# A change to a kernel

A Trainium2 kernel in Tile for eight cores. Each change is traced through the code before it is run; then its result is given, and at the end why.

## The inputs

From the reference program:

~~~python
D_MODEL = 1024
BATCH = 1
SEQ = 4096
DEPTH = 1
CHUNK = 64
N_MIXERS = 4
GROUP_WIDTH = D_MODEL // N_MIXERS
HEAD_DIM = 64
N_HEADS = GROUP_WIDTH // HEAD_DIM
RWKV_W_LORA = 64
RWKV_A_LORA = 64
RWKV_GN_EPS = 64e-5
POOL_WINDOWS = (2, 4, 8, 16)
POOL_GROUP = GROUP_WIDTH // len(POOL_WINDOWS)
MLSTM_CONV = 4
ROPE_BASE = 10000.0
D_PLE = 256
LN_EPS = 1e-5
HEAD_NORM_EPS = 1e-6
DEEPNORM_ALPHA = (2.0 * DEPTH) ** 0.25
DEEPNORM_BETA = (8.0 * DEPTH) ** -0.25
RWKV_SHIFT_COLS = 3 * GROUP_WIDTH + RWKV_W_LORA + RWKV_A_LORA
COL_SIZES = (RWKV_SHIFT_COLS, GROUP_WIDTH,
             GROUP_WIDTH, GROUP_WIDTH,
             2 * GROUP_WIDTH, GROUP_WIDTH, N_HEADS, N_HEADS,
             GROUP_WIDTH, GROUP_WIDTH,
             GROUP_WIDTH, GROUP_WIDTH, GROUP_WIDTH, GROUP_WIDTH)
N_COLS = sum(COL_SIZES)
kernel_name = "hymba_style_rwkv7_pool_mlstm_retnet_deepnorm"
_first_inputs = setup_float32
_narrow_inputs = setup_float32
~~~

## The kernel

This version passes the check below. Parts that the changes do not touch are left out, as marked.

~~~python
import math
import ml_dtypes
import numpy as np
from concourse import bass, mybir
from concourse.libnrt import PhysicalAddress, get_dma_mask_from_physical, logical_to_physical_core_id
F32 = mybir.dt.float32
BF = mybir.dt.bfloat16
ACTF = mybir.ActivationFunctionType
ALU = mybir.AluOpType
AX = mybir.AxisListType
NPBF = ml_dtypes.bfloat16
NCORE = 8
S_LOC = 512
L = 64
NC_ = 8
ALPHA = 2.0 ** 0.25
LN32 = math.log(32.0)
C0 = 0.5 * math.exp(-0.5)
SEQAX = ("core_a", "core_b", "hbm")
O_RW, O_RWG, O_PLU, O_PLG, O_QK, O_MV, O_MO, O_MG = 0, 896, 1152, 1408, 1664, 2176, 2440, 2696
O_RQ, O_RK, O_RV, O_RG = 2952, 3208, 3464, 3720
def input_shard_spec():
    return {"p": (None, None, SEQAX, None)}
def _consts():
    P = 128
    idx = np.arange(P)
    hd = idx // 64
    same = (hd[:, None] == hd[None, :]).astype(np.float32)
    ident = np.eye(P, dtype=np.float32)
    cols = {}
    cols["ident"] = ident
    cols["jm"] = same / 64.0
    cols["jo"] = same
    cols["cm"] = ident - same / 64.0
    perm = np.zeros((P, P), np.float32)
    perm[idx ^ 1, idx] = 1.0
# ... lines 37 to 78 left out
    tri = (idx[:, None] <= idx[None, :]).astype(np.float32)
    cf = np.concatenate([ident, tri, np.ones((P, P), np.float32)], 1)
    pos = np.arange(4096, dtype=np.float64)
    inv = 10000.0 ** (-np.arange(0, 64, 2) / 64.0)
# ... lines 83 to 101 left out
    for c in range(NCORE):
        for ii in range(8):
            for p in range(2):
                if ii < c:
                    pc[c, :, ii * 2 + p] = g[2 * p + hd] ** (512.0 * (c - ii))
            pc[c, :, 16 + ii:48:8] = 0.0 if ii < c else -1e30
            pc[c, :, 48 + ii:80:8] = 1.0 if ii < c else 0.0
            pc[c, :, 80 + ii:112:8] = 0.0 if ii == 0 else 1.0
        pc[c, :, 112] = 0.0 if c == 0 else 1.0
        for p in range(2):
            w = win[2 * p + hd]
            pc[c, :, 113 + p] = 1.0 / w
            for tt in range(16):
                pc[c, :, 116 + p * 16 + tt] = w / np.minimum(tt + 1, w) if c == 0 else 1.0
    return off, cb, cf, rot.reshape(NCORE * P, 8 * 512).astype(NPBF), pc.reshape(NCORE * P, 160)
def kernel(tc, ins, outs):
    nc = tc.nc
    out = outs[0]
    off, cb_np, cf_np, rot_np, pc_np = _consts()
    cb_d = nc.inline_tensor(cb_np, name="cb")
    cf_d = nc.inline_tensor(cf_np, name="cf")
    rot_d = nc.inline_tensor(rot_np, name="rot")
    pc_d = nc.inline_tensor(pc_np, name="pcs")
    pid = nc.partition_id()
    V, A, G, T, SY = nc.vector, nc.scalar, nc.gpsimd, nc.tensor, nc.sync
    from contextlib import ExitStack
    ctx = ExitStack()
    cst = ctx.enter_context(tc.sbuf_pool(name="cst", bufs=1))
    wp = ctx.enter_context(tc.sbuf_pool(name="wp", bufs=3))
    wk = ctx.enter_context(tc.sbuf_pool(name="wk", bufs=1))
    tmp = ctx.enter_context(tc.sbuf_pool(name="tmp", bufs=2))
    ps = ctx.enter_context(tc.psum_pool(name="ps", bufs=4))
    alt = [0]
    def pst(dt=F32, tag="p"):
        if tag == "c":
            alt[0] ^= 1
            tag = "rn"[alt[0]]
        if tag == "f":
            alt[0] ^= 1
            tag = "pr"[alt[0]]
        n = 512 if dt == F32 else 1024
        return ps.tile([128, n], dt, name="ps_" + tag, tag=tag, bufs=2)
    stream = ["r"]
    FB, BB = {"r": 3, "g": 3}, {"r": 6, "g": 6, "p": 3}
    def fb(name, w=512):
        st_ = stream[0]
        return tmp.tile([128, 528], F32, name=name, tag="f" + st_, bufs=FB[st_])[:, 0:w]
    def bt_(name, w=512):
        st_ = stream[0]
        return tmp.tile([128, 516], BF, name=name, tag="b" + st_, bufs=BB[st_])[:, 0:w]
    def wkt(shape, dt, name, tag=None):
        return wk.tile(shape, dt, name=name, tag=tag or name)
    def xload(b, eng):
        t = tmp.tile([128, 1024], BF, name=f"xt{b}", tag="xt", bufs=4)
        eng.dma_start(out=t[:], in_=ins["x"][0, bass.ds(pid * 512 + b * 128, 128), :])
        return t
    cb = cst.tile([128, cb_np.shape[1]], BF, name="cbt")
    A.dma_start(out=cb[:, 0:128], in_=cb_d[:, 0:128])
    xts = [xload(b, SY) for b in range(4)]
    xh = tmp.tile([128, 1024], BF, name="xh", tag="xh", bufs=1)[0:16, :]
    SY.dma_start(out=xh[:], in_=ins["x"][0, bass.ds(((pid + 7) % 8) * 512 + 496, 16), :])
    pcs = cst.tile([128, 160], F32, name="pcst")
    A.dma_start(out=pcs[:], in_=pc_d[bass.ds(pid * 128, 128), :])
    win = ins["w_in"][0].rearrange("(k p) c -> p k c", p=128)
    def wload(src, c0, n, eng, name):
        big = n > 264
        t = wp.tile([128, 8, 512 if big else 264], BF, name="w_" + name, tag="w" if big else "ws", bufs=3 if big else 2)
        eng.dma_start(out=t[:, :, :n], in_=src[:, :, c0:c0 + n])
        return t
    wB = wload(win, 512, 384, SY, "B")
    wA = wload(win, 0, 512, SY, "A")
    SY.dma_start(out=cb[:, 128:], in_=cb_d[:, 128:])
    prow = cst.tile([48, 128], BF, name="prow")
    prows = [("rw_mu", 7), ("rw_w0", 2), ("rw_a0", 2), ("rw_kk", 2), ("rw_ka", 2), ("rw_rk", 2),
             ("rw_ln_w", 2), ("rw_ln_b", 2), ("pl_scale", 2), ("ml_ln_w", 2)]
    G.memset(prow[:], 0.0)
    po, r0 = {}, 0
    for nm, n in prows:
        G.dma_start(out=prow[r0:r0 + n, :], in_=ins[nm][0].rearrange("(r c) -> r c", c=128))
        po[nm] = r0
        r0 += n
    G.dma_start(out=prow[r0:r0 + 16, :], in_=ins["ml_conv"][0].rearrange("k (r c) -> (k r) c", c=128))
    po["conv"] = r0
    lora = cst.tile([128, 256], BF, name="lora")
    SY.dma_start(out=lora[0:64, :], in_=ins["rw_w2"][0])
    SY.dma_start(out=lora[64:128, :], in_=ins["rw_a2"][0])
    wC = wload(win, O_QK, 512, SY, "C")
    wD = wload(win, O_MV, 264, SY, "D")
    gb = cst.tile([128, 8], BF, name="gb")
    SY.dma_start(out=gb[:, 0:4], in_=ins["ml_ib"][0].partition_broadcast(128))
    SY.dma_start(out=gb[:, 4:8], in_=ins["ml_fb"][0].partition_broadcast(128))
    cf = cst.tile([128, 384], F32, name="cft")
    SY.dma_start(out=cf[:], in_=cf_d[:, :])
    wE = wload(win, O_RV, 256, SY, "E")
    rot = cst.tile([128, 8, 512], BF, name="rott")
    SY.dma_start(out=rot[:], in_=rot_d[bass.ds(pid * 128, 128), :].rearrange("p (a b) -> p a b", a=8))
    wF = wload(win, O_RQ, 512, SY, "F")
    plw = cst.tile([128, 2, 128], BF, name="plw")
    G.memset(plw[:], 0.0)
    for gi in range(4):
        o = (gi % 2) * 64
        SY.dma_start(out=plw[o:o + 64, gi // 2, o:o + 64], in_=ins["pl_w"][0, gi])
    def C(nm, a=0, b=None):
        o, n = off[nm]
        return cb[:, o + a:o + (n if b is None else b)]
    ident = C("ident")
    nf = pcs[:, 112:113]
    xT = cst.tile([128, 8, 528], BF, name="xT")
    ph = pst(BF)
    for k in range(8):
        T.transpose(ph[:, k * 16:k * 16 + 16], xh[:, k * 128:k * 128 + 128], ident[0:16, 0:16])
    V.tensor_scalar(xT[:, :, 0:16], ph[:, 0:128].rearrange("p (k c) -> p k c", k=8), nf, None, op0=ALU.mult)
    for b in range(4):
        pt = pst(BF)
        for k in range(8):
            T.transpose(pt[:, k * 128:k * 128 + 128], xts[b][:, k * 128:k * 128 + 128], ident)
        src = pt[:, :].rearrange("p (k c) -> p k c", k=8)
        dst = xT[:, :, 16 + b * 128:16 + b * 128 + 128]
        if b % 2 == 0:
            V.tensor_copy(dst, src)
        else:
            A.copy(dst, src)
    pp_ = pst(BF)
    T.transpose(pp_[:, 0:48], prow[:, :], ident[0:48, 0:48])
    pr = cst.tile([128, 48], F32, name="pr")
    V.tensor_copy(pr[:], pp_[:, 0:48])
    def PR(nm, i=0, n=1):
        return pr[:, po[nm] + i:po[nm] + i + n]
    dp = cst.tile([128, 32], F32, name="dp")
    V.tensor_scalar(dp[:, 0:7], PR("rw_mu", 0, 7), -1.0, 1.0, op0=ALU.mult, op1=ALU.add)
    V.tensor_scalar(dp[:, 7:9], PR("rw_w0", 0, 2), 0.5, None, op0=ALU.mult)
    V.tensor_scalar(dp[:, 9:11], PR("rw_a0", 0, 2), 0.5, None, op0=ALU.mult)
    V.tensor_scalar(dp[:, 11:13], PR("rw_ka", 0, 2), 0.5, None, op0=ALU.mult)
    V.tensor_scalar(dp[:, 13:15], PR("rw_ka", 0, 2), -0.5, 1.0, op0=ALU.mult, op1=ALU.add)
    V.tensor_scalar(dp[:, 15:17], PR("rw_kk", 0, 2), -1.0, None, op0=ALU.mult)
    V.memset(dp[:, 17:18], -LN32)
    for i, e in enumerate([1e-6, 4e-6, 64e-5, 4e-5]):
        V.memset(dp[:, 18 + i:19 + i], e)
    jrk = cst.tile([128, 2, 128], BF, name="jrk")
    for p in range(2):
        V.tensor_scalar(jrk[:, p, :], C("jo"), PR("rw_rk", p), None, op0=ALU.mult)
    fill = ["p"]
    def proj(w, c0, m=128):
        t = pst(tag=fill[0])
        for k in range(8):
            T.matmul(t[:m, :], lhsT=w[:, k, c0:c0 + m], rhs=xT[:, k, 16:528], start=(k == 0), stop=(k == 7))
        return t
    def halo(items):
        t = pst()
        for i, (w, c0) in enumerate(items):
            for k in range(8):
                T.matmul(t[:, i * 16:i * 16 + 16], lhsT=w[:, k, c0:c0 + 128], rhs=xT[:, k, 0:16],
                         start=(k == 0), stop=(k == 7))
        return t
    items = [(wA, 0), (wA, 128), (wA, 256), (wA, 384), (wB, 0), (wB, 128), (wB, 256)]
    hz = halo(items)
    tm0 = cst.tile([128, 7], F32, name="tm0")
    V.tensor_tensor(tm0[:].unsqueeze(2), hz[:, 0:112].rearrange("p (a b) -> p a b", a=7)[:, :, 15:16],
                    PR("rw_mu", 0, 7).unsqueeze(2), op=ALU.mult)
    zl = wk.tile([128, 8, 512], BF, name="zl")
    for j in [6, 2, 3, 0, 1, 4, 5]:
        z = proj(*items[j])
        tm = bt_("tm")
        V.tensor_copy(tm[:, 0:1], tm0[:, j:j + 1])
        A.activation(tm[:, 1:512], z[:, 0:511], ACTF.Identity, scale=PR("rw_mu", j))
        V.scalar_tensor_tensor(zl[:, j, :], z[:, :], dp[:, j:j + 1], tm, op0=ALU.mult, op1=ALU.add)
    twl = bt_("twl")[0:64, :]
    A.activation(twl[:], zl[0:64, 6, :], ACTF.Tanh)
    Ep = [wk.tile([128, 8, 65], BF, name=f"Ep{p}", tag=f"GS{p}") for p in range(2)]
    Em = [wk.tile([128, 512], BF, name=f"Em{p}", tag=f"YL{p}") for p in range(2)]
    BK = [wk.tile([128, 8, 3, 64], BF, name=f"BK{p}") for p in range(2)]
    AR = [wk.tile([128, 8, 2, 64], BF, name=f"AR{p}") for p in range(2)]
    bon = [wk.tile([128, 512], BF, name=f"bon{p}") for p in range(2)]
    Dsw = wk.tile([128, 2, 8], F32, name="Dsw")
    def c8(ap):
        return ap.rearrange("p (c t) -> p c t", c=8)
    tws = [[wk.tile([128, 512], F32, name=f"tw{p}{i}", tag=f"PB{p}{i}") for i in range(2)] for p in range(2)]
    for p in range(2):
        r_, k_, v_ = zl[:, p, :], zl[:, 2 + p, :], zl[:, 4 + p, :]
        uw = pst(tag="c")
        T.matmul(uw[:, :], lhsT=lora[0:64, p * 128:p * 128 + 128], rhs=twl[:, :], start=True, stop=True)
        ua = pst(tag="c")
        T.matmul(ua[:, :], lhsT=lora[64:128, p * 128:p * 128 + 128], rhs=zl[64:128, 6, :], start=True, stop=True)
        tw = tws[p][0]
        A.activation(tw[:], uw[:, :], ACTF.Tanh, bias=dp[:, 7 + p:8 + p], scale=0.5)
        ta = tws[p][1]
        A.activation(ta[:], ua[:, :], ACTF.Tanh, bias=dp[:, 9 + p:10 + p], scale=0.5)
    for p in range(2):
        r_, k_, v_ = zl[:, p, :], zl[:, 2 + p, :], zl[:, 4 + p, :]
        tw, ta = tws[p]
        tw1 = fb("tw1")
        V.tensor_scalar(tw1[:], tw[:], 1.0, None, op0=ALU.add)
        sc = fb("scn")
        V.tensor_tensor_scan(sc[:], C("reset"), tw1[:], 0.0, op0=ALU.mult, op1=ALU.add)
        G.memset(Ep[p][:, :, 0:1], 1.0)
        A.activation(Ep[p][:, :, 1:65], c8(sc[:]), ACTF.Exp, scale=-C0)
        A.activation(Em[p][:], sc[:], ACTF.Exp, scale=C0)
        V.tensor_copy(Dsw[0:64, p, :].unsqueeze(2), Ep[p][64:128, :, 64:65])
        V.tensor_copy(Dsw[64:128, p, :].unsqueeze(2), Ep[p][0:64, :, 64:65])
        na = bt_("na", 512)
        V.tensor_scalar(na[:], ta[:], -0.5, -0.5, op0=ALU.mult, op1=ALU.add)
        kg = bt_("kg", 512)
        V.tensor_scalar(kg[:], ta[:], dp[:, 11 + p:12 + p], dp[:, 13 + p:14 + p], op0=ALU.mult, op1=ALU.add)
        kp = bt_("kp", 512)
        V.tensor_tensor(kp[:], k_, kg[:], op=ALU.mult)
        sq = bt_("sq", 512)
        A.activation(sq[:], k_, ACTF.Square, scale=PR("rw_kk", p))
        ss = pst(tag="c")
        T.matmul(ss[:, :], lhsT=C("jo"), rhs=sq[:], start=True, stop=True)
        rn = fb("rn")
        V.tensor_scalar(rn, ss[:, :], 1e-24, None, op0=ALU.max)
# ... lines 313 to 327 left out
    SC_ = [wk.tile([128, 2080], BF, name=f"SC{p}")[:, 0:2048].rearrange("p (h c t) -> p h c t", h=2, c=8) for p in range(2)]
    SC = [[SC_[p][:, h] for h in range(2)] for p in range(2)]
    ZV = [[wk.tile([128, 8, 128], BF, name=f"ZV{p}{h}") for h in range(2)] for p in range(2)]
    BT_ = [wk.tile([128, 2, 8, 64], BF, name=f"BT{p}") for p in range(2)]
    BT = [[BT_[p][:, h] for h in range(2)] for p in range(2)]
    W_ = [wk.tile([128, 8, 128], BF, name=f"W{p}") for p in range(2)]
    PBt = [[wk.tile([128, 8, 128], BF, name=f"PB{p}{i}") for i in range(2)] for p in range(2)]
    QBt = [[wk.tile([128, 8, 128], BF, name=f"QB{p}{i}") for i in range(2)] for p in range(2)]
    RB = [[wk.tile([128, 8, 64], BF, name=f"RB{p}{i}") for i in range(2)] for p in range(2)]
    XX = [wk.tile([128, 9, 128], BF, name=f"XX{p}") for p in range(2)]
    HS = [slice(0, 64), slice(64, 128)]
    VC = [slice(0, 64), slice(64, 128)]
    KC = [slice(64, 128), slice(0, 64)]
# ... lines 341 to 348 left out
    flip = [0]
    def evac(dst, src):
        flip[0] += 1
        if flip[0] % 4:
            A.copy(dst, src)
        else:
            V.tensor_copy(dst, src)
    for p in range(2):
        for h in range(2):
# ... lines 358 to 375 left out
            for c in range(8):
                T.transpose(tv8[ks, c, :], zl[hs, 4 + p, c * 64:c * 64 + 64], ident[hs, hs])
            evac(ZV[p][h][ks, :, VC[h]], tv8[ks])
            ta_ = pst(BF, "c")
            ta8 = ta_[:, 0:512].rearrange("p (c t) -> p c t", c=8)
            for c in range(8):
                T.transpose(ta8[hs, c, :], AR[p][hs, c, 0, :], ident[hs, hs])
            evac(W_[p][hs, :, KC[h]], ta8[hs])
            tb = pst(BF, "c")
            tb8 = tb[:, 0:512].rearrange("p (c t) -> p c t", c=8)
            for c in range(8):
                T.transpose(tb8[:, c, :], BK[p][hs, c, h:h + 2, :], ident[hs, hs])
            evac(BT[p][h], tb8)
            t = pst(tag="c")
# ... lines 390 to 416 left out
    TT = [RB[p][1] for p in range(2)]
    MB = [wk.tile([128, 8, 128], BF, name=f"MB{p}", tag=f"PB{p}1") for p in range(2)]
    NN = [wk.tile([128, 8, 128], BF, name=f"NN{p}", tag=f"PB{p}0") for p in range(2)]
# ... lines 420 to 431 left out
            t = pst(tag="c")
            t8 = c8(t[:, :])
            for c in range(8):
                T.matmul(t8[ks, c, :], lhsT=ZV[p][h][hs, c, KC[h]], rhs=BT[p][h][hs, c, :], start=True, stop=True)
            V.tensor_tensor(MB[p][ks, :, ks], t8[ks], C("i64")[ks].unsqueeze(1).to_broadcast([64, 8, 64]), op=ALU.add)
        t = pst(tag="c")
        t8 = c8(t[:, :])
        for h in range(2):
            ks = HS[1 - h]
            for c in range(8):
                T.matmul(t8[ks, c, :], lhsT=BT[p][h][:, c, :], rhs=ZV[p][h][:, c, VC[h]], start=True, stop=True)
            V.tensor_tensor(NN[p][ks, :, VC[h]], t8[ks], Dsw[ks, p, :].unsqueeze(2).to_broadcast([64, 8, 64]), op=ALU.mult)
    for c in range(8):
        for p in range(2):
            t = pst(tag="c")
            T.matmul(t[:, 0:128], lhsT=MB[p][:, c, :], rhs=XX[p][:, c, :], start=True, stop=True)
            V.scalar_tensor_tensor(XX[p][:, c + 1, :], t[:, 0:128], Dsw[:, p, c:c + 1], NN[p][:, c, :], op0=ALU.mult, op1=ALU.add)
    PAY2 = wk.tile([128, 2, 192], BF, name="PAY2")
    G.memset(PAY2[:], 0.0)
    for p in range(2):
        for h in range(2):
            ks = HS[1 - h]
            t = pst(BF, "c")
            T.transpose(t[ks, 0:64], XX[p][ks, 8, KC[h]], ident[ks, ks])
            V.tensor_copy(PAY2[ks, p, ks], t[ks, 0:64])
            V.tensor_copy(PAY2[ks, p, 128:192], XX[p][ks, 8, VC[h]])
    RCV2 = cst.tile([128, 8, 384], BF, name="RCV2")
    groups = [list(range(8))]
    with tc.collective(replica_groups=groups, shared_outs=[RCV2[:]], sems=1, stream="x2") as cc:
        inc = cc.remote_dma_broadcast_einops(RCV2[:], PAY2[:].rearrange("p a b -> p (a b)"), remote_sem=cc.sems[0], repeat="R p f -> S p R f")
        cc.wait_inc(cc.sems[0], inc, acquire=[RCV2[:]])
    YR_ = [wk.tile([128, 2, 512], BF, name=f"YR{p}", tag=f"QB{p}0") for p in range(2)]
    YR = [[YR_[p][:, h] for h in range(2)] for p in range(2)]
    YL = [wk.tile([128, 512], BF, name=f"YL{p}") for p in range(2)]
    GS = [wk.tile([128, 8, 65], BF, name=f"GS{p}")[:].rearrange("p a b -> p (a b)")[:, 0:512] for p in range(2)]
    for p in range(2):
        for h in range(2):
            hs, ks = HS[h], HS[1 - h]
            t = pst(tag="c")
            t8 = c8(t[:, :])
            T.matmul(t8, lhsT=C("sha" if h == 0 else "shb"), rhs=AR[p][:, :, 1, :], start=True, stop=False, skip_group_check=True)
            for c in range(8):
                T.matmul(t8[:, c, :], lhsT=ZV[p][h][:, c, :], rhs=SC[p][h][:, c, 64:128], start=False, stop=(c == 7), skip_group_check=True)
            evac(YR[p][h], t[:, :])
            t = pst(tag="c")
            for c in range(8):
                T.matmul(t[:, c * 64:c * 64 + 64], lhsT=XX[p][ks, c, :], rhs=YR[p][h][ks, c * 64:c * 64 + 64], start=True, stop=True)
            V.tensor_tensor(YL[p][hs, :], t[hs, :], YR[p][h][hs, :], op=ALU.add)
            evac(GS[p][ks, :], t[ks, :])
    stream[0] = "g"
    hq = halo([(wC, 0), (wC, 128), (wC, 256), (wC, 384)])
    cq = wk.tile([128, 4, 512], BF, name="cq")
    for j in [2, 3, 0, 1]:
        zq = bt_("zq", 515)
        z = proj(wC, j * 128)
        V.tensor_copy(zq[:, 0:3], hq[:, j * 16 + 13:j * 16 + 16])
        A.copy(zq[:, 3:515], z[:, :])
        acc = None
        for tap in range(4):
            w_ap = pr[:, po["conv"] + tap * 4 + j:po["conv"] + tap * 4 + j + 1]
            src = zq[:, tap:tap + 512]
            nw = fb("cacc")
            if acc is None:
                A.activation(nw[:], src, ACTF.Identity, scale=w_ap)
            else:
                V.scalar_tensor_tensor(nw[:], src, w_ap, acc[:], op0=ALU.mult, op1=ALU.add)
            acc = nw
        th = bt_("th", 512)
        A.activation(th[:], acc[:], ACTF.Tanh, scale=0.5)
        V.scalar_tensor_tensor(cq[:, j, :], th[:], 1.0, acc[:], op0=ALU.add, op1=ALU.mult)
    rv = wk.tile([128, 4, 256], BF, name="rv")
    VL = wk.tile([128, 4, 4, 128], BF, name="VL")
    G.memset(VL[:], 1.0)
    gt = wk.tile([128, 4, 8], F32, name="gt")
    for b in range(4):
        t = pst()
        for k in range(8):
            T.matmul(t[:, 0:256], lhsT=xT[:, k, 16 + b * 128:144 + b * 128], rhs=wE[:, k, 0:256], start=(k == 0), stop=(k == 7))
        A.copy(rv[:, b, :], t[:, 0:256])
        t = pst()
        for k in range(8):
            T.matmul(t[:, 0:264], lhsT=xT[:, k, 16 + b * 128:144 + b * 128], rhs=wD[:, k, 0:264], start=(k == 0), stop=(k == 7))
        t2_ = t[:, 0:256].rearrange("p (a e d) -> p a e d", a=2, e=2)
        for e in range(2):
            A.copy(VL[:, b, :, :].rearrange("p (a e) d -> p a e d", e=2)[:, :, e, HS[e]], t2_[:, :, e, :])
        V.tensor_copy(gt[:, b, :], t[:, 256:264])
    gs = wk.tile([128, 16, 16], F32, name="gs")
    V.tensor_tensor(gt[:], gt[:], gb[:].unsqueeze(1).to_broadcast([128, 4, 8]), op=ALU.add)
    def g16(i, n=1):
        return gs[:, i, :].rearrange("p (b h) -> p b h", b=4)
    fr = gt[:, :, 4:8]
    V.tensor_scalar(g16(0), fr, 0.0, None, op0=ALU.min)
    V.scalar_tensor_tensor(g16(1), g16(0), 2.0, fr, op0=ALU.mult, op1=ALU.subtract)
    A.activation(g16(2), g16(1), ACTF.Exp)
    V.tensor_scalar(g16(2), g16(2), 1.0, None, op0=ALU.add)
    A.activation(g16(3), g16(2), ACTF.Ln)
    V.tensor_tensor(g16(4), g16(0), g16(3), op=ALU.subtract)
    t = pst(tag="m")
    T.matmul(t[:, 0:16], lhsT=cf[:, 128:256], rhs=gs[:, 4, :], start=True, stop=True)
    t2b = pst(tag="m")
    T.matmul(t2b[:, 0:16], lhsT=cf[:, 256:384], rhs=gs[:, 4, :], start=True, stop=True)
    V.tensor_copy(gs[:, 5, :], t2b[:, 0:16])
    V.memset(gs[:, 6, 0:4], 0.0)
    for b in range(3):
        V.tensor_tensor(gs[:, 6, 4 * b + 4:4 * b + 8], gs[:, 6, 4 * b:4 * b + 4], gs[:, 5, 4 * b:4 * b + 4], op=ALU.add)
    fseg = gs[:, 7, 0:4]
    V.tensor_tensor(fseg, gs[:, 6, 12:16], gs[:, 5, 12:16], op=ALU.add)
    V.tensor_tensor(gs[:, 8, :], t[:, 0:16], gs[:, 6, :], op=ALU.add)
    V.tensor_tensor(g16(9), gt[:, :, 0:4], g16(8), op=ALU.subtract)
    ta_ = pst(tag="m")
# ... lines 542 to 545 left out
    ar_ = wk.tile([4, 512], F32, name="ar_")
    br_ = wk.tile([4, 512], F32, name="br_")
    A.copy(ar_[:], ta_[0:4, :])
    A.copy(br_[:], tb_[0:4, :])
    Ml = wk.tile([4, 512], F32, name="Ml")
    V.tensor_tensor_scan(Ml[:], ar_[:], ar_[:], -3.0e38, op0=ALU.max, op1=ALU.max)
    dg = wk.tile([4, 8], F32, name="dg")
# ... lines 553 to 557 left out
    V.tensor_tensor(g16(11), g16(9), mend.unsqueeze(1).to_broadcast([128, 4, 4]), op=ALU.subtract)
# ... lines 559 to 561 left out
    rq = [wk.tile([128, 512], BF, name=f"rq{p}") for p in range(2)]
    rkk = [wk.tile([128, 512], BF, name=f"rk{p}") for p in range(2)]
    for i, (dst, p) in enumerate([(rkk, 0), (rkk, 1), (rq, 0), (rq, 1)]):
        isk = dst is rkk
        z = proj(wF, (256 if isk else 0) + p * 128)
        zb = bt_("zb", 512)
        A.copy(zb[:], z[:, :])
        sw = pst(tag="m")
        T.matmul(sw[:, :], lhsT=C("perm"), rhs=zb[:], start=True, stop=True)
        t1 = bt_("t1", 512)
        V.tensor_tensor(t1[:], zb[:], rot[:, (4 if isk else 0) + p, :], op=ALU.mult)
        t2 = bt_("t2", 512)
        V.tensor_tensor(t2[:], sw[:, :], rot[:, (6 if isk else 2) + p, :], op=ALU.mult)
        V.tensor_tensor(dst[p][:], t1[:], t2[:], op=ALU.add)
    KW = wk.tile([128, 6, 256], BF, name="KW", tag="BK0")[:, 0:4, :]
    KR = wk.tile([128, 6, 256], BF, name="KR", tag="BK1")[:, 0:4, :]
    t = pst(BF, "m")
    t4 = t[:, :].rearrange("p (b d) -> p b d", b=4)
    for b in range(4):
        for p in range(2):
            T.transpose(t4[:, b, p * 128:p * 128 + 128], cq[:, 2 + p, b * 128:b * 128 + 128], ident)
    V.tensor_tensor(KW.rearrange("p b (h d) -> p (b h) d", h=4), t[:, :].rearrange("p (e d) -> p e d", d=64),
                    wsg.unsqueeze(2).to_broadcast([128, 16, 64]), op=ALU.mult)
    t = pst(BF, "m")
    t4 = t[:, :].rearrange("p (b d) -> p b d", b=4)
    for b in range(4):
        for p in range(2):
            T.transpose(t4[:, b, p * 128:p * 128 + 128], rkk[p][:, b * 128:b * 128 + 128], ident)
    A.copy(KR, t4)
    PW = 276
    PAY1 = wk.tile([128, PW], BF, name="PAY1")
    for p in range(2):
        t = pst(tag="m")
        for h in range(2):
            for b in range(4):
                vsl = VL[:, b, 2 * p + h, 0:65] if h == 0 else VL[:, b, 2 * p + h, 63:128]
                T.matmul(t[HS[h], 0:65], lhsT=KW[:, b, (2 * p + h) * 64:(2 * p + h) * 64 + 64], rhs=vsl, start=(b == 0), stop=(b == 3))
        A.copy(PAY1[:, p * 65:p * 65 + 65], t[:, 0:65])
    RL = wk.tile([128, 2, 4, 64], F32, name="RL")
# ... lines 601 to 614 left out
    RCV1 = cst.tile([128, 8, PW], BF, name="RCV1")
    with tc.collective(replica_groups=groups, shared_outs=[RCV1[:]], sems=1, stream="x1") as cc:
        inc = cc.remote_dma_broadcast_einops(RCV1[:], PAY1[:], remote_sem=cc.sems[0], repeat="R p f -> S p R f")
        cc.wait_inc(cc.sems[0], inc, acquire=[RCV1[:]])
    sg = wk.tile([128, 8, 512], BF, name="sg", tag="zl")
    mxt = [wk.tile([128, 2, 512], BF, name=f"mx{i}", tag=tg) for i, tg in enumerate(["ZV11", "QB01", "ZV10", "QB11"])]
    mx = lambda k: mxt[k // 2][:, k % 2, :]
    so_ = [wk.tile([128, 512], BF, name=f"so{p}", tag=f"RB{p}0") for p in range(2)]
    def silu2(dst, z):
        th = bt_("th2", 512)
        A.activation(th[:], z[:, :], ACTF.Tanh, scale=0.5)
        V.scalar_tensor_tensor(dst, th[:], 1.0, z[:, :], op0=ALU.add, op1=ALU.mult)
    def headnorm(y_bf, eps, dst, tag="m"):
        yc = pst(tag=tag)
        T.matmul(yc[:, :], lhsT=C("cm"), rhs=y_bf, start=True, stop=True)
        sq = bt_("sqn", 512)
        A.activation(sq[:], yc[:, :], ACTF.Square)
        vr = pst(tag=tag)
        T.matmul(vr[:, :], lhsT=C("jm"), rhs=sq[:], start=True, stop=True)
        rs = fb("rs")
        A.activation(rs[:], vr[:, :], ACTF.Abs_reciprocal_sqrt, bias=dp[:, eps:eps + 1])
        V.tensor_tensor(dst, yc[:, :], rs[:], op=ALU.mult)
    SA = wk.tile([128, 8, 2, 64], BF, name="SA", tag="PB00")
# ... lines 638 to 646 left out
    SIN = wk.tile([128, 2, 128], BF, name="SIN")
    G.memset(SIN[:], 0.0)
    for h in range(2):
        ks = HS[1 - h]
        V.tensor_copy(SIN[ks, :, VC[h]], SA[ks, bass.ds(pid, 1), :, :].rearrange("p c a f -> p (c a) f"))
    for p in range(2):
        t = pst(tag="r")
# ... lines 654 to 657 left out
    m8 = wk.tile([128, 8, 32], F32, name="m8")
    def hc_(i):
        return m8[:, i, :].rearrange("p (h c) -> p h c", h=4)
    V.tensor_copy(hc_(0), sc1[:, :, 0:4].rearrange("p c h -> p h c"))
# ... lines 662 to 664 left out
    mm = wk.tile([128, 24], F32, name="mm")
# ... lines 666 to 674 left out
    wPp = wk.tile([128, 2, 8], F32, name="wPp")
# ... lines 676 to 678 left out
    cw = wk.tile([128, 8, 2, 65], F32, name="cw", tag="SC0")
    V.tensor_tensor(cw[:], RCV1[:, :, 0:130].rearrange("p c (a f) -> p c a f", a=2),
                    wPp[:].rearrange("p a c -> p c a").unsqueeze(3).to_broadcast([128, 8, 2, 65]), op=ALU.mult)
    cn = wk.tile([128, 2, 65], F32, name="cn")
    V.tensor_reduce(cn[:], cw[:].rearrange("p c a f -> p a f c"), axis=AX.X, op=ALU.add)
    CIN = wk.tile([128, 2, 128], BF, name="CIN")
# ... lines 685 to 688 left out
    rw_ = wk.tile([128, 8, 2, 64], F32, name="rw_", tag="SC1")
    V.tensor_tensor(rw_[:], RCV1[:, :, 132:260].rearrange("p c (a f) -> p c a f", a=2),
                    pcs[:, 0:16].rearrange("p (c a) -> p c a", a=2).unsqueeze(3).to_broadcast([128, 8, 2, 64]), op=ALU.mult)
    rin = wk.tile([128, 2, 64], F32, name="rin")
    V.tensor_reduce(rin[:], rw_[:].rearrange("p c a f -> p a f c"), axis=AX.X, op=ALU.add)
    RP = wk.tile([128, 2, 4, 128], BF, name="RP", tag="BT0")
# ... lines 695 to 697 left out
    dnp = wk.tile([128, 1040], F32, name="dnp", tag="SC0")[:, 0:1024].rearrange("p (a t) -> p a t", a=2)
    hbs = [wk.tile([128, 512], BF, name=f"hb{p}", tag=f"AR{p}") for p in range(2)]
    MR = bt_("MR", 512)
# ... lines 701 to 704 left out
    for i in range(2):
# ... lines 706 to 708 left out
        V.tensor_tensor(MR[64 * i + 32:64 * i + 36, :], nM[i][:], hi[:], op=ALU.subtract)
    def SEL(i):
        return C("sel", i * 128, i * 128 + 128)
    for p in range(2):
# ... lines 713 to 723 left out
        for h in range(2):
# ... lines 725 to 729 left out
            T.matmul(nbm[:, :], lhsT=SEL(hd), rhs=MR[:], start=True, stop=False)
            T.matmul(nbm[:, :], lhsT=ident, rhs=C("negm").unsqueeze(1).to_broadcast([128, 4, 128]), start=False, stop=True)
            num = pst(tag="m")
            T.matmul(num[:, :], lhsT=CIN[hs, p, :], rhs=qh[hs, :], start=True, stop=False, skip_group_check=True)
            for b in range(4):
                n = 512 - 128 * b
                D = bt_("D", 512)
# ... lines 737 to 743 left out
                V.tensor_tensor(Pb[:, 0:n], st[:, 0:n], D[:, 0:n], op=ALU.mult)
                T.matmul(num[:, b * 128:512], lhsT=VL[:, b, hd, :], rhs=Pb[:, 0:n], start=False, stop=(b == 3), skip_group_check=True)
            A.activation(dnp[hs, p, :], num[ks, :], ACTF.Abs)
            A.copy(hb[hs, :], num[hs, :])
        V.tensor_tensor(dnp[:, p, :], dnp[:, p, :], fl[:], op=ALU.max)
    yrs = [wk.tile([128, 512], BF, name=f"yr{p}", tag=f"RB{p}1") for p in range(2)]
    for p in range(2):
# ... lines 751 to 761 left out
        for b in range(4):
            T.matmul(y[:, b * 128:b * 128 + 128], lhsT=RP[:, p, b, :], rhs=rq[p][:, b * 128:b * 128 + 128], start=(b == 0), stop=False, skip_group_check=True)
        for h in range(2):
            hc = (2 * p + h) * 64
            for b in range(4):
                T.matmul(y[HS[h], b * 128:b * 128 + 128], lhsT=rv[:, b, hc:hc + 64], rhs=Pms[h][:, b, :], start=False, stop=(b == 3), skip_group_check=True)
        A.copy(yrs[p][:], y[:, :])
    fill[0] = "f"
    stream[0] = "p"
    wG = wload(win, O_MO, 512, SY, "G")
    wK = wload(win, O_RG, 256, SY, "K")
    wJ = wload(win, O_RWG, 256, SY, "J")
    wH = wload(win, O_PLU, 512, SY, "H")
    for p in range(2):
        z = proj(wG, p * 128)
# ... lines 777 to 787 left out
    for p in range(2):
# ... lines 789 to 793 left out
        s2 = fb("s2", 527)
        s4 = fb("s4", 527)
        G.tensor_tensor(s2[:, 1:527], u[:, 1:527], u[:, 0:526], op=ALU.add)
        if p == 0:
            G.tensor_tensor(s4[64:128, 3:527], s2[64:128, 3:527], s2[64:128, 1:525], op=ALU.add)
            G.tensor_copy(s4[0:64, 15:527], s2[0:64, 15:527])
            res = s4
        else:
            G.tensor_tensor(s4[:, 3:527], s2[:, 3:527], s2[:, 1:525], op=ALU.add)
            G.tensor_tensor(s2[:, 7:527], s4[:, 7:527], s4[:, 3:523], op=ALU.add)
            G.tensor_tensor(s4[64:128, 15:527], s2[64:128, 15:527], s2[64:128, 7:519], op=ALU.add)
            G.tensor_copy(s4[0:64, 15:527], s2[0:64, 15:527])
            res = s4
        G.tensor_tensor(res[:, 15:31], res[:, 15:31], pcs[:, 116 + p * 16:132 + p * 16], op=ALU.mult)
        stream[0] = "p"
        dd = bt_("dd", 512)
        V.scalar_tensor_tensor(dd[:], res[:, 15:527], pcs[:, 113 + p:114 + p], u[:, 15:527], op0=ALU.mult, op1=ALU.subtract)
        t = pst(tag="f")
        T.matmul(t[:, :], lhsT=plw[:, p, :], rhs=dd[:], start=True, stop=True)
        V.scalar_tensor_tensor(mx(2 + p), t[:, :], PR("pl_scale", p), sg[:, 2 + p, :], op0=ALU.mult, op1=ALU.mult)
    stream[0] = "p"
    ptk = tmp.tile([128, 1024], BF, name="ptk", tag="xh", bufs=1)[:].rearrange("p (b d) -> p b d", b=4)
    SY.dma_start(out=ptk, in_=ins["p"][0, 0].rearrange("(b p) d -> p b d", p=128))
    plew = [wk.tile([128, 1024], BF, name=f"plew{k}", tag=["W1", "BT1"][k]) for k in range(2)]
    for k in range(2):
        SY.dma_start(out=plew[k][:], in_=ins["ple_w"][0, k * 128:k * 128 + 128, :])
    pT = wk.tile([128, 2, 512], BF, name="pT", tag="W0")
    t = pst(BF, "f")
    for b in range(4):
        for k in range(2):
            T.transpose(t[:, k * 512 + b * 128:k * 512 + b * 128 + 128], ptk[:, b, k * 128:k * 128 + 128], ident)
    A.copy(pT[:], t[:, :].rearrange("p (k c) -> p k c", k=2))
    gview = ins["ple_gate"][0].rearrange("(k p) c -> p k c", p=128)
    wPG = [wload(gview, 512 * n, 512, SY, f"PG{n}") for n in range(2)]
    pre = cst.tile([128, 4, 1024], BF, name="pre", tag="rott")
    def ple_block(b):
        xb = xload(b, SY)
        G.tensor_scalar(xb[:], xb[:], 2.0 * ALPHA, None, op0=ALU.mult)
        for n in range(2):
            tg = pst(tag="f")
            for k in range(8):
                T.matmul(tg[:, :], lhsT=xT[:, k, 16 + b * 128:144 + b * 128], rhs=wPG[n][:, k, :], start=(k == 0), stop=(k == 7))
            tp = pst(tag="f")
            for k in range(2):
                T.matmul(tp[:, :], lhsT=pT[:, k, b * 128:b * 128 + 128], rhs=plew[k][:, n * 512:n * 512 + 512], start=(k == 0), stop=(k == 1))
            th = bt_("thp", 512)
            A.activation(th[:], tg[:, :], ACTF.Tanh, scale=0.5)
            pl = bt_("pl")
            V.scalar_tensor_tensor(pl[:], th[:], 1.0, tp[:, :], op0=ALU.add, op1=ALU.mult)
            G.tensor_tensor(pre[:, b, n * 512:n * 512 + 512], xb[:, n * 512:n * 512 + 512], pl[:], op=ALU.add)
    for b in range(2):
        ple_block(b)
    stream[0] = "g"
    for p in range(2):
        yn = bt_("yn")
        headnorm(YL[p][:], 20, yn[:])
        t2 = bt_("yt2")
        V.tensor_scalar(t2[:], yn[:], PR("rw_ln_w", p), PR("rw_ln_b", p), op0=ALU.mult, op1=ALU.add)
        V.tensor_tensor(t2[:], t2[:], bon[p][:], op=ALU.add)
        V.tensor_tensor(mx(p), t2[:], sg[:, p, :], op=ALU.mult)
    for p in range(2):
        yn = bt_("yn")
        headnorm(yrs[p][:], 18, yn[:])
        V.tensor_tensor(mx(6 + p), yn[:], sg[:, 6 + p, :], op=ALU.mult)
    for p in range(2):
        A.activation(dnp[:, p, :], dnp[:, p, :], ACTF.Abs_reciprocal_sqrt)
        A.activation(dnp[:, p, :], dnp[:, p, :], ACTF.Square)
        hn_ = bt_("hn")
        V.tensor_tensor(hn_[:], hbs[p][:], dnp[:, p, :], op=ALU.mult)
        ho = bt_("ho", 512)
        V.scalar_tensor_tensor(ho[:], so_[p][:], 1.0, hn_[:], op0=ALU.add, op1=ALU.mult)
        yn = bt_("yn")
        headnorm(ho[:], 19, yn[:])
        V.scalar_tensor_tensor(mx(4 + p), yn[:], PR("ml_ln_w", p), sg[:, 4 + p, :], op0=ALU.mult, op1=ALU.mult)
    stream[0] = "p"
    for b in range(2, 4):
        ple_block(b)
    oview = ins["w_out"][0].rearrange("(k p) c -> p k c", p=128)
    wO = [wload(oview, 512 * n, 512, SY, f"O{n}") for n in range(2)]
    lng = [wk.tile([128, 1024], BF, name=f"lng{i}", tag=f"ZV0{i}") for i in range(2)]
    SY.dma_start(out=lng[0][:], in_=ins["ln_g"][0].partition_broadcast(128))
    SY.dma_start(out=lng[1][:], in_=ins["ln_b"][0].partition_broadcast(128))
    gat = [nc.dram_tensor(f"gat{b}", [8, 128, 1024], BF) for b in range(4)]
    NE = 8
    with tc.collective(replica_groups=groups, shared_outs=[g[:, :, :] for g in gat], sems=4, stream="out") as cc:
        for b in range(4):
            vv = wk.tile([128, 1024], F32, name="vv", tag=f"SC{b % 2}")
            for n in range(2):
                t = pst(tag="prnm"[b])
                for i, k in enumerate([2, 3, 6, 7, 4, 5, 0, 1]):
                    T.matmul(t[:, :], lhsT=mx(k)[:, b * 128:b * 128 + 128], rhs=wO[n][:, k, :], start=(i == 0), stop=(i == 7))
                V.tensor_tensor(vv[:, n * 512:n * 512 + 512], t[:, :], pre[:, b, n * 512:n * 512 + 512], op=ALU.add)
            st = tmp.tile([128, 2, 6], F32, name="bst", tag="bst")
            for n in range(2):
                V.bn_stats(st[:, n, :], vv[:, n * 512:n * 512 + 512])
            mv = tmp.tile([128, 4], F32, name="mv", tag="mv")
            V.bn_aggr(mv[:, 0:2], st[:])
            A.activation(mv[:, 2:3], mv[:, 1:2], ACTF.Abs_reciprocal_sqrt, bias=dp[:, 21:22])
            V.scalar_tensor_tensor(mv[:, 3:4], mv[:, 0:1], -1.0, mv[:, 2:3], op0=ALU.mult, op1=ALU.mult)
            ost = tmp.tile([128, 1024], BF, name="ost", tag="xt", bufs=4)
            A.activation(ost[:], vv[:], ACTF.Identity, bias=mv[:, 3:4], scale=mv[:, 2:3])
            V.tensor_tensor(ost[:], ost[:], lng[0][:], op=ALU.mult)
            V.tensor_tensor(ost[:], ost[:], lng[1][:], op=ALU.add)
            for arm in tc.SwitchCoreId([mybir.EngineType.Pool], n=128):
                rank = arm.logical % 8
                src = int(arm) % 128
                dst = logical_to_physical_core_id(arm.logical - rank, arm.node_id_4, trn_type="TRN2")
                ok = get_dma_mask_from_physical(src, dst)
                eng = [e for e in range(16) if ok >> e & 1][:NE]
                assert len(eng) == NE, (src, dst, hex(ok))
                pa = PhysicalAddress.from_phys(dst)
                cc.remote_dma(gat[b][rank], ost[:], remote_sem=cc.sems[b], pid=pa.pnc, routing_id=pa.rid,
                              dma_engine_mask=sum(1 << e for e in eng))
                if rank == 0:
                    cc.wait_inc(cc.sems[b], 8 * NE, acquire=[gat[b][:, :, :]])
    ov = out[0].rearrange("(r b p) d -> b r p d", r=8, b=4)
    with tc.If(pid == 0):
        for b in range(4):
            (SY if b % 2 else A).dma_start(out=ov[b], in_=gat[b][:, :, :])
    ctx.close()
~~~

## The check

Each version is built for the chip and then run in the instruction-level simulator with its race detector on. The run must end, and the outputs must be finite and agree with the reference within bounds. A version can fail by a data race, a semaphore race, a deadlock, NaN or inf, wrong values, a read of memory that it has not written, or a refusal by the build. The simulator fills memory that was never written with NaN and refuses most reads of bytes that still belong to an earlier tile. Tile gives a tile its slot at its first write; tiles of one tag take their slots in the order in which the code first writes them, while other ready work may be reordered; a deadlock over slots is found when the kernel is built.

## Change 1, to the kernel above

~~~diff
--- before.py
+++ after.py
@@ -157,6 +157,18 @@
         return t
     cb = cst.tile([128, cb_np.shape[1]], BF, name="cbt")
     A.dma_start(out=cb[:, 0:128], in_=cb_d[:, 0:128])
+    prow = [cst.tile([[17, 24][i], 128], BF, name=f"prow{i}") for i in range(2)]
+    po = {}
+    def pload(eng, i, r0, nm, n):
+        src = ins["ml_conv"][0].rearrange("k (r c) -> (k r) c", c=128) if nm == "ml_conv" else ins[nm][0].rearrange("(r c) -> r c", c=128)
+        eng.dma_start(out=prow[i][r0:r0 + n, :], in_=src)
+        po[nm] = 17 * i + r0
+    pload(A, 0, 0, "rw_mu", 7)
+    pload(A, 0, 7, "rw_w0", 2)
+    pload(A, 0, 9, "rw_a0", 2)
+    pload(G, 0, 11, "rw_kk", 2)
+    pload(G, 0, 13, "rw_ka", 2)
+    pload(G, 0, 15, "rw_rk", 2)
     xts = [xload(b, SY) for b in range(4)]
     xh = tmp.tile([128, 1024], BF, name="xh", tag="xh", bufs=1)[0:16, :]
     SY.dma_start(out=xh[:], in_=ins["x"][0, bass.ds(((pid + 7) % 8) * 512 + 496, 16), :])
@@ -171,17 +183,9 @@
     wB = wload(win, 512, 384, SY, "B")
     wA = wload(win, 0, 512, SY, "A")
     SY.dma_start(out=cb[:, 128:], in_=cb_d[:, 128:])
-    prow = cst.tile([48, 128], BF, name="prow")
-    prows = [("rw_mu", 7), ("rw_w0", 2), ("rw_a0", 2), ("rw_kk", 2), ("rw_ka", 2), ("rw_rk", 2),
-             ("rw_ln_w", 2), ("rw_ln_b", 2), ("pl_scale", 2), ("ml_ln_w", 2)]
-    G.memset(prow[:], 0.0)
-    po, r0 = {}, 0
-    for nm, n in prows:
-        G.dma_start(out=prow[r0:r0 + n, :], in_=ins[nm][0].rearrange("(r c) -> r c", c=128))
-        po[nm] = r0
-        r0 += n
-    G.dma_start(out=prow[r0:r0 + 16, :], in_=ins["ml_conv"][0].rearrange("k (r c) -> (k r) c", c=128))
-    po["conv"] = r0
+    for r0, nm in [(0, "rw_ln_w"), (2, "rw_ln_b"), (4, "pl_scale"), (6, "ml_ln_w")]:
+        pload(G, 1, r0, nm, 2)
+    pload(G, 1, 8, "ml_conv", 16)
     lora = cst.tile([128, 256], BF, name="lora")
     SY.dma_start(out=lora[0:64, :], in_=ins["rw_w2"][0])
     SY.dma_start(out=lora[64:128, :], in_=ins["rw_a2"][0])
@@ -221,10 +225,10 @@
             V.tensor_copy(dst, src)
         else:
             A.copy(dst, src)
+    pr = cst.tile([128, 41], F32, name="pr")
     pp_ = pst(BF)
-    T.transpose(pp_[:, 0:48], prow[:, :], ident[0:48, 0:48])
-    pr = cst.tile([128, 48], F32, name="pr")
-    V.tensor_copy(pr[:], pp_[:, 0:48])
+    T.transpose(pp_[:, 0:17], prow[0][:, :], ident[0:17, 0:17])
+    V.tensor_copy(pr[:, 0:17], pp_[:, 0:17])
     def PR(nm, i=0, n=1):
         return pr[:, po[nm] + i:po[nm] + i + n]
     dp = cst.tile([128, 32], F32, name="dp")
@@ -259,7 +263,7 @@
     V.tensor_tensor(tm0[:].unsqueeze(2), hz[:, 0:112].rearrange("p (a b) -> p a b", a=7)[:, :, 15:16],
                     PR("rw_mu", 0, 7).unsqueeze(2), op=ALU.mult)
     zl = wk.tile([128, 8, 512], BF, name="zl")
-    for j in [6, 2, 3, 0, 1, 4, 5]:
+    for j in [6, 4, 2, 0, 3, 1, 5]:
         z = proj(*items[j])
         tm = bt_("tm")
         V.tensor_copy(tm[:, 0:1], tm0[:, j:j + 1])
@@ -479,6 +483,9 @@
             V.tensor_tensor(YL[p][hs, :], t[hs, :], YR[p][h][hs, :], op=ALU.add)
             evac(GS[p][ks, :], t[ks, :])
     stream[0] = "g"
+    pp_ = pst(BF, "m")
+    T.transpose(pp_[:, 0:24], prow[1][:, :], ident[0:24, 0:24])
+    V.tensor_copy(pr[:, 17:41], pp_[:, 0:24])
     hq = halo([(wC, 0), (wC, 128), (wC, 256), (wC, 384)])
     cq = wk.tile([128, 4, 512], BF, name="cq")
     for j in [2, 3, 0, 1]:
@@ -488,7 +495,7 @@
         A.copy(zq[:, 3:515], z[:, :])
         acc = None
         for tap in range(4):
-            w_ap = pr[:, po["conv"] + tap * 4 + j:po["conv"] + tap * 4 + j + 1]
+            w_ap = pr[:, po["ml_conv"] + tap * 4 + j:po["ml_conv"] + tap * 4 + j + 1]
             src = zq[:, tap:tap + 512]
             nw = fb("cacc")
             if acc is None:
@@ -841,8 +848,6 @@
             pl = bt_("pl")
             V.scalar_tensor_tensor(pl[:], th[:], 1.0, tp[:, :], op0=ALU.add, op1=ALU.mult)
             G.tensor_tensor(pre[:, b, n * 512:n * 512 + 512], xb[:, n * 512:n * 512 + 512], pl[:], op=ALU.add)
-    for b in range(2):
-        ple_block(b)
     stream[0] = "g"
     for p in range(2):
         yn = bt_("yn")
@@ -866,22 +871,28 @@
         headnorm(ho[:], 19, yn[:])
         V.scalar_tensor_tensor(mx(4 + p), yn[:], PR("ml_ln_w", p), sg[:, 4 + p, :], op0=ALU.mult, op1=ALU.mult)
     stream[0] = "p"
-    for b in range(2, 4):
-        ple_block(b)
     oview = ins["w_out"][0].rearrange("(k p) c -> p k c", p=128)
-    wO = [wload(oview, 512 * n, 512, SY, f"O{n}") for n in range(2)]
+    wO0 = wload(oview, 0, 512, SY, "O0")
+    wO1 = [wload(oview, 512 + 256 * n, 256, SY, f"O1{n}") for n in range(2)]
     lng = [wk.tile([128, 1024], BF, name=f"lng{i}", tag=f"ZV0{i}") for i in range(2)]
     SY.dma_start(out=lng[0][:], in_=ins["ln_g"][0].partition_broadcast(128))
     SY.dma_start(out=lng[1][:], in_=ins["ln_b"][0].partition_broadcast(128))
     gat = [nc.dram_tensor(f"gat{b}", [8, 128, 1024], BF) for b in range(4)]
     NE = 8
+    ov = out[0].rearrange("(r b p) d -> b r p d", r=8, b=4)
     with tc.collective(replica_groups=groups, shared_outs=[g[:, :, :] for g in gat], sems=4, stream="out") as cc:
         for b in range(4):
+            ple_block(b)
             vv = wk.tile([128, 1024], F32, name="vv", tag=f"SC{b % 2}")
             for n in range(2):
                 t = pst(tag="prnm"[b])
                 for i, k in enumerate([2, 3, 6, 7, 4, 5, 0, 1]):
-                    T.matmul(t[:, :], lhsT=mx(k)[:, b * 128:b * 128 + 128], rhs=wO[n][:, k, :], start=(i == 0), stop=(i == 7))
+                    lh = mx(k)[:, b * 128:b * 128 + 128]
+                    if n == 0:
+                        T.matmul(t[:, :], lhsT=lh, rhs=wO0[:, k, :], start=(i == 0), stop=(i == 7))
+                    else:
+                        for q in range(2):
+                            T.matmul(t[:, q * 256:q * 256 + 256], lhsT=lh, rhs=wO1[q][:, k, 0:256], start=(i == 0 and q == 0), stop=(i == 7), skip_group_check=True)
                 V.tensor_tensor(vv[:, n * 512:n * 512 + 512], t[:, :], pre[:, b, n * 512:n * 512 + 512], op=ALU.add)
             st = tmp.tile([128, 2, 6], F32, name="bst", tag="bst")
             for n in range(2):
@@ -906,8 +917,6 @@
                               dma_engine_mask=sum(1 << e for e in eng))
                 if rank == 0:
                     cc.wait_inc(cc.sems[b], 8 * NE, acquire=[gat[b][:, :, :]])
-    ov = out[0].rearrange("(r b p) d -> b r p d", r=8, b=4)
-    with tc.If(pid == 0):
-        for b in range(4):
-            (SY if b % 2 else A).dma_start(out=ov[b], in_=gat[b][:, :, :])
+            with tc.If(pid == 0):
+                SY.dma_start(out=ov[b], in_=gat[b][:, :, :])
     ctx.close()
~~~

### Trace

1. The hunks, in order.
 - Hunk 1: `prow` becomes two cst tiles of 17 and 24 rows; `pload` fills rows and sets `po`; three loads go on A, three on G.
 - Hunk 2: the memset and old loop go; five ploads fill tile 1 on G.
 - Hunk 3: `pr` shrinks to 41 columns; a 17-column transpose goes into tag "p".
 - Hunk 4: the order of `j` for `zl`.
 - Hunk 5: a second transpose, 24 columns, tag "m", into `pr[:, 17:41]`.
 - Hunk 6: key "conv" becomes "ml_conv".
 - Hunks 7 and 8: `ple_block` moves into the "out" collective; `wO` becomes `wO0` (tag "w") and two halves `wO1` (tag "ws"), whose matmuls share a bank.
 - Hunk 9: the output `tc.If` moves into the loop over b, on SY only.

2. Row coverage, since `G.memset(prow[:], 0.0)` is gone. Tile 0 gets rows 0:7, 7:9, 9:11, 11:13, 13:15, 15:17, which is all 17. Tile 1 gets 0:2, 2:4, 4:6, 6:8, 8:24, which is all 24. No NaN row reaches the transposes.

3. The indices. `po[nm] = 17 * i + r0` gives rw_mu 0, rw_w0 7, rw_a0 9, rw_kk 11, rw_ka 13, rw_rk 15, rw_ln_w 17, rw_ln_b 19, pl_scale 21, ml_ln_w 23, ml_conv 25. The last conv column is 25 + 3*4 + 3 = 40, inside 41. For j=2, tap=1 the column is 31, row (k=1, r=2) of the conv view, as intended.

4. Is any late column read before hunk 5 writes it? The printed early reads are rw_mu, rw_w0, rw_a0, rw_ka, rw_kk and rw_rk, all below 17. The first printed read above 16 is `w_ap` in the conv loop, after `V.tensor_copy(pr[:, 17:41], pp_[:, 0:24])`. rw_ln_w, pl_scale and ml_ln_w come later still. Lines 313 to 327 and the other left-out ranges are not visible; no guess is made there.

5. Are the loads on A legal? The Trainium skill's DMA page says a casting DMA needs the GpSimd path, and the old loads ran there. `ins["x"]`, `ins["rw_w2"]`, `ins["ml_ib"]` and `ins["ln_g"]` already go to BF tiles through SY, also a hardware path, so inputs of both matrix and vector kind are bf16. That rw_mu, rw_w0 and rw_a0 share this dtype is inferred from those lines, not printed.

6. The 17-column transpose writes 2-byte elements, an odd count. The Trainium skill's PSUM page says that such a transpose writes pairs as one word and that an odd count zeroes the half-word after the last element. Here that half-word is column 17 of `pp_`, in its own tile, and the reader is `pp_[:, 0:17]`. Columns 0 to 15 form aligned pairs; column 16 takes the low half of its word. Values 0:17 are right. The operand shapes agree: input [17, 128], identity [17, 17], output [128, 17]. The 24-column one is even.

7. The order `[6, 4, 2, 0, 3, 1, 5]` covers 0 to 6 once each. Each trip uses `items[j]`, column j of tm0 and dp, and `zl[:, j, :]`. `twl` and the rest come after the loop. The order alone changes.

8. Weight slots in "w", bufs 3. First writes run B, A, C, F, G, H, PG0, PG1, O0. PG0 and PG1 now live until `ple_block(3)`. Could O0 starve? With PG0 and PG1 held, one slot remains; its previous holder is among F, G and H, whose readers all precede the out loop. O0 gets it and needs nothing from `ple_block`. A fourth "w" tile would have cycled, but the other half of `w_out` is elsewhere.

9. Slots in "ws", bufs 2: D, E, K, J, O10, O11. The width 256 is not above 264, so `wO1` does land here. D and E are read in the gate loop; K and J hold the RG and RWG columns, needed for `sg` (their readers are in lines 777 to 787, left out), and `sg` is consumed before the loop. The two halves fit, and `rhs=wO1[q][:, k, 0:256]` stays inside the loaded 256.

10. The shared bank for n=1. At i=0, q=0 `start` is true and clears the written bits of the whole 2 KiB bank, setting those of columns 0:256. At i=0, q=1 `start` is false; bits of 256:512 are clear, so it overwrites and sets. At i=1 both add; at i=7 both add and stop. Does q=1 need to come after q=0? Yes, and the writes are in the code's order on one engine into one bank; the PSUM page says matmuls land in issue order. The kernel's `y[:, b * 128:b * 128 + 128]` with `start=(b == 0)` has the same dependence on order across disjoint columns. No second clear falls in the group.

11. "xt", bufs 4, is now interleaved: xts 0 to 3, xb0, ost0, xb1, ost1, xb2, ost2, xb3, ost3. Can an `ost` wait on a send that never frees it? xb0 is free once its G adds are done, so xb2 can take its slot; ost2 can take xb1's; xb3 takes xb2's; ost3 takes xb3's. At the end ost0 to ost3 hold the four slots, so slots taken from a free pool need no send to finish. If a sent slot is chosen instead, the send only has to end its read.

12. Other tiles living longer: `plew` (W1, BT1), `pT` (W0) and `xT`, which has a tag of its own. `vv` takes SC0 and SC1, whose `dnp` use ended in the head-norm loop; `lng` takes ZV00 and ZV01. No tag meets a long-lived tile. `stream[0] = "p"` is set before the loop, so `thp` and `pl` rotate in "bp". PSUM tags stay p, r, n, m at two banks each, and `ple_block(b)` finishes its p and r tiles locally.

13. Cross-core order. On core 0 Pool sends block b, then `cc.wait_inc(cc.sems[b], 8 * NE, ...)` holds it until 64, and only then may it run the G work of `ple_block(b + 1)`. Is there a cycle? Cores 1 to 7 have no `cc.wait_inc` of their own in this collective and send b without anything from core 0 in the loop; core 0's own share is sent before its wait. At each b the 64 increments arrive. The result is serial but ends.

14. The read of `gat[b]` inside the collective. `SY.dma_start(out=ov[b], in_=gat[b][:, :, :])` follows the arms, and `acquire=[gat[b][:, :, :]]` ties those bytes to the wait, so the read is ordered after all eight writers. Each b has its own tensor and semaphore, so block b+1 cannot meet wait b nor overwrite `gat[b]`. Cores other than 0 skip the DMA. Whether the builder objects to a `tc.If` inside the collective is not stated; the arms of `SwitchCoreId` are already branches there.

15. Weighing. No certain fault was found. The leftover risks are a builder rule on the odd transpose or on the nested `tc.If`, and slot release of `ost`. The riskiest new access is the read of `gat[b]` before the collective ends, closed by `cc.wait_inc(cc.sems[b], 8 * NE, acquire=[gat[b][:, :, :]])`. The forecast is a pass.

Verdict before the run: it passes the check (chance of passing: 75 in 100).

### Result

The version passed the check.

## Why change 1 passed

A near version deadlocked:

~~~text
concourse.bass_interp.DeadlockException: Deadlock detected!
Tile w_O1_2455 (needed by I-2456, InstDMACopy from kernel.py::169) is waiting for a slot of tag 'w' of pool 'wp' (bufs=3); all of that tag's slots are held by w_O0_2453, w_PG0_2364, w_PG1_2366.
Tile ps_r_2718 (needed by I-2719, InstMatmult from kernel.py::882) is waiting for a slot of tag 'r' of pool 'ps' (bufs=2); all of that tag's slots are held by ps_r_2692, ps_r_2709.
If the tiles on a line above must be live at the same time, raise bufs= for their tag or give some of them another tag.
[cut]
~~~

From that version to this one (the hunks that bear on the fault; 6 others are left out):

~~~diff
--- before.py
+++ after.py
@@ -489,5 +496,5 @@
         acc = None
         for tap in range(4):
-            w_ap = pr[:, po["conv"] + tap * 4 + j:po["conv"] + tap * 4 + j + 1]
+            w_ap = pr[:, po["ml_conv"] + tap * 4 + j:po["ml_conv"] + tap * 4 + j + 1]
             src = zq[:, tap:tap + 512]
             nw = fb("cacc")
@@ -866,5 +873,6 @@
     stream[0] = "p"
     oview = ins["w_out"][0].rearrange("(k p) c -> p k c", p=128)
-    wO = [wload(oview, 512 * n, 512, SY, f"O{n}") for n in range(2)]
+    wO0 = wload(oview, 0, 512, SY, "O0")
+    wO1 = [wload(oview, 512 + 256 * n, 256, SY, f"O1{n}") for n in range(2)]
     lng = [wk.tile([128, 1024], BF, name=f"lng{i}", tag=f"ZV0{i}") for i in range(2)]
     SY.dma_start(out=lng[0][:], in_=ins["ln_g"][0].partition_broadcast(128))
~~~

The easiest place to break is the weight pool. Tag "w" has `bufs=3`, and `ple_block(b)` inside the out loop keeps `wPG[0]` and `wPG[1]` in use until b = 3. One slot is left for `w_out`.

The near version loaded both 512-wide halves with that tag. Its message says `w_O1_2455` waits for tag 'w' while `w_O0_2453, w_PG0_2364, w_PG1_2366` hold all three slots. O1 is first needed at b = 0, n = 1; PG0 and PG1 are still needed by the later blocks' `ple_block`, which stand behind it in the code. The 'r' line, `ps_r_2718` waiting on `ps_r_2692, ps_r_2709`, is likely the other end of the same cycle; the cut message does not show it whole.

Here `wO1 = [wload(oview, 512 + 256 * n, 256, SY, f"O1{n}") for n in range(2)]` sends the second half to "ws", since 256 is not above 264. Its two slots are free by then: the sequence is D, E, K, J, O10, O11. The rule, from the message and `wload`, is that tiles of one tag live together must not exceed `bufs`.

The two halves then share one PSUM bank. `start=(i == 0 and q == 0)` clears the bank's bits once, so by the Trainium skill's PSUM page q = 1 first overwrites and then accumulates.

On a chip. No chip run of this version is shown, and a pass in the simulator leaves that open.

The trace in hindsight. The forecast was right. Steps 8 and 9 decided it: three "w" tiles live, the other half in "ws"; step 10 closed the shared bank.

Step 13 is false: wait_inc "holds it until 64, and only then may it run the G work". By default it executes nothing and holds no engine; core 0's later accesses to `gat[b]` wait. "The result is serial" falls with it. Step 14's reliance on `acquire` stands.

Step 8's claim that a "fourth "w" tile would have cycled" is borne out by the near run. The pass settles the doubts about `tc.If` inside the collective and the 17-column transpose for build and simulator only. Step 9 rested on left-out readers of K and J, step 5 on an inferred dtype. Step 12 is loose on one point: `dnp` has tag SC0 only, and the last printed holder of SC1 before `vv` is `rw_`, which is also read before the loop, so its conclusion stands.

To carry over. When work that uses loaded weights is moved into a later loop, count per tag the tiles that must be live together, with the loop's own loads, against `bufs`. If a load is split to fit another tag and the matmuls of its parts are interleaved in one bank, check that only the first matmul into the shared bank has `start`.
